# A change to a kernel

A Trainium2 kernel in raw Bass. Each change is traced through the code before it is run; then its result is given, and at the end why.

## The inputs

From the reference program:

~~~python
D_MODEL = 1024
BATCH = 1
SEQ = 512
DEPTH = 2
DEC_BATCH = 8
DEC_SEQ = 4
PAST_LEN = 2048
PAGE_SIZE = 128
HEAD_DIM = 64
A_HEADS = 4
B_HEADS = 6
C_HEADS = 6
A_W = A_HEADS * HEAD_DIM
B_W = B_HEADS * HEAD_DIM
C_W = C_HEADS * HEAD_DIM
MIX_W = A_W + B_W + C_W
CHUNK = 128
PATTERNS = ((128, 1), (512, 4), (2048, 16))
MAX_WINDOW = 2048
QBLK = 128
ROT_DIM = HEAD_DIM // 4
ROPE_THETA = 500000.0
CONV_W = 4
DELTA_CHUNK = 64
N_GROUPS = 4
EXP_PER_GROUP = 8
N_EXPERTS = N_GROUPS * EXP_PER_GROUP
TOP_K = 2
D_EXPERT = 256
MOE_TOKEN_BLOCK = 1024
EPS = 1e-6
PROJ_SIZES = (A_W, A_W, B_W, B_W, B_W, C_W, C_W, C_W, C_W, C_HEADS, C_HEADS)
PROJ_W = 2 * A_W + 3 * B_W + 4 * C_W + 2 * C_HEADS
kernel_name = 'hymba_gmlp_dilated_gdn_hmoe_step'
_drawn_inputs = setup_inputs
def setup_inputs(seed: int = 0) -> dict:
    key = jax.random.key(seed)
    ks = jax.random.split(key, 24)
    f32 = jnp.float32
    win_rows = min(MAX_WINDOW, PAST_LEN)
    def nrm(k, shape, scale):
        return jax.random.normal(k, shape, f32) * scale
    dt = jnp.exp(jax.random.uniform(ks[13], (DEPTH, C_HEADS), f32, math.log(1e-3), math.log(1e-1)))
    return {
        'x_prompt': nrm(ks[0], (BATCH, SEQ, D_MODEL), 1.0),
        'x_sample': nrm(ks[1], (DEC_BATCH, DEC_SEQ, D_MODEL), 1.0),
        'cache_win_k': nrm(ks[2], (DEPTH, DEC_BATCH, win_rows, B_HEADS, HEAD_DIM), 1.0),
        'cache_win_v': nrm(ks[3], (DEPTH, DEC_BATCH, win_rows, B_HEADS, HEAD_DIM), 1.0),
        'state_conv': nrm(ks[4], (DEPTH, DEC_BATCH, CONV_W - 1, 3 * C_W), 1.0),
        'state_delta': nrm(ks[5], (DEPTH, DEC_BATCH, C_HEADS, HEAD_DIM, HEAD_DIM), 0.1),
        'norm1_g': 1.0 + nrm(ks[6], (DEPTH, D_MODEL), 0.1),
        'w_in': nrm(ks[7], (DEPTH, D_MODEL, PROJ_W), D_MODEL ** -0.5),
        'a_vnorm_g': 1.0 + nrm(ks[8], (DEPTH, A_W), 0.1),
        'a_ws': nrm(ks[9], (DEPTH, A_HEADS, CHUNK, CHUNK), CHUNK ** -0.5),
        'a_bs': 1.0 + nrm(ks[10], (DEPTH, A_HEADS, CHUNK), 0.1),
        'c_conv_w': nrm(ks[11], (DEPTH, CONV_W, 3 * C_W), 0.5),
        'c_a_log': jnp.log(jax.random.uniform(ks[12], (DEPTH, C_HEADS), f32, 1.0, 16.0)),
        'c_dt_bias': dt + jnp.log(-jnp.expm1(-dt)),
        'c_norm_g': 1.0 + nrm(ks[14], (DEPTH, HEAD_DIM), 0.1),
        'w_out': nrm(ks[15], (DEPTH, MIX_W, D_MODEL), MIX_W ** -0.5),
        'norm2_g': 1.0 + nrm(ks[16], (DEPTH, D_MODEL), 0.1),
        'w_group': nrm(ks[17], (DEPTH, D_MODEL, N_GROUPS), D_MODEL ** -0.5),
        'w_router': nrm(ks[18], (DEPTH, D_MODEL, N_EXPERTS), D_MODEL ** -0.5),
        'w1': nrm(ks[19], (DEPTH, N_EXPERTS, D_MODEL, D_EXPERT), D_MODEL ** -0.5),
        'w3': nrm(ks[20], (DEPTH, N_EXPERTS, D_MODEL, D_EXPERT), D_MODEL ** -0.5),
        'w2': nrm(ks[21], (DEPTH, N_EXPERTS, D_EXPERT, D_MODEL), D_EXPERT ** -0.5),
        'final_g': 1.0 + nrm(ks[22], (D_MODEL,), 0.1),
    }
def setup_inputs(seed=0):
    import zlib
    import numpy as np
    out = dict(_drawn_inputs(seed))
    spreads = {}
    factors = {}
    for name, (base, spread) in spreads.items():
        noise = np.random.default_rng([zlib.crc32(name.encode()), seed]).standard_normal(out[name].shape)
        drawn = base * np.exp(spread * noise) if base else spread * noise
        out[name] = __import__('jax').numpy.asarray(drawn.astype(out[name].dtype))
    for name, factor in factors.items():
        out[name] = (out[name] * factor).astype(out[name].dtype)
    return out
~~~

## The kernel

This version passes the check below. Parts that the changes do not touch are left out, as marked.

~~~python
from contextlib import ExitStack
import numpy as np
import concourse.bass as bass
from concourse import mybir
F32 = mybir.dt.float32
U32 = mybir.dt.uint32
I32 = mybir.dt.int32
ALU = mybir.AluOpType
ACT = mybir.ActivationFunctionType
AX = mybir.AxisListType.X
DEPTH, D, SEQ, DB, DS, PAST = 2, 1024, 512, 8, 4, 2048
NP, KT = SEQ // 128, D // 128
# ... lines 13 to 15 left out
HD, AH, BH, CH = 64, 4, 6, 6
AW, BW, CW = AH * HD, BH * HD, CH * HD
# ... lines 18 to 36 left out
def constants():
# ... lines 38 to 42 left out
    t["ident"] = np.eye(128)
# ... lines 44 to 87 left out
        m = np.where(own, logmult(s[:, None] - (j % DS)[None, :], SCALE), NEG)
        new.append(m)
    sm = np.concatenate([sm] + new, 1)
    sm[r >= BH * DS] = 0.0
    t["smask"] = sm
    t["ownhead"] = (r // DS)[:, None] == np.arange(BH)[None, :]
    t["token16"] = (i // 32)[:, None] * DS + s[:, None] == np.arange(4 * DS)[None, :]
    inv = np.power(f(500000.0), (-np.arange(0, 16, 2, dtype=f) / f(16))).astype(f)
    pos = np.zeros((128, NT), f)
    for q in range(NP):
        pos[:, q] = 128 * q + i
    pos[:NS, NP] = PAST + j % DS
    ang = (pos[:, :, None] * inv[None, None, :]).astype(f)
    t["cos"] = np.cos(ang.astype(np.float64)).reshape(128, -1)
    t["sin"] = np.sin(ang.astype(np.float64)).reshape(128, -1)
    at, parts, n = {}, [], 0
    for k, v in t.items():
        v = np.asarray(v, f)
        at[k] = (n, v.shape[0], v.shape[1])
        full = np.zeros((128, v.shape[1]), f)
        full[: v.shape[0]] = v
        parts.append(full)
        n += v.shape[1]
    return np.ascontiguousarray(np.concatenate(parts, 1)), at
STEPS = BH * NP
OUT_ORDER = [NP] + list(range(NP))
# ... lines 114 to 119 stand in the diff
FIRST_KEYS = ([("kd", 0)], [("kd", 1)], [("kd", 2), ("kd", 3)], [("kr", 0), ("kr", 1)], [("kr", 2)], [("kr", 3)])
def beside(t, point):
    return [n for n in range(NSIDE) if SIDE_AT[n] == (t, point)]
def side_jobs(n):
    if n < 6:
        name, g = ("bq", "bk")[n % 2], n // 2
        return [(name, g), (name + "s", g)], []
    i = n - 6
    a = [("P", i - 2)] if 0 <= i - 2 < STEPS else []
    v = [("O", i - 3)] if 0 <= i - 3 < STEPS else []
    return a, v + ([("S", i)] if i < STEPS else [])
def schedule():
    a, v = [], []
    a.append(("tapsT",))
    for t in range(NT):
        v += [("norm1", t, 0), ("norm1", t, 1)]
    for i in range(NCT + 2):
        if i < NCT:
            a += ([("convR", i // 3)] if i % 3 == 0 else []) + [("convP", i), ("convS", i)]
        if i >= 2:
            v += [("qkvP", i - 2), ("qkvS", i - 2)]
    v += [("tail", i) for i in range(3)]
    for piece in "ABC":
        for t in range(NT):
            a += [(piece, t, 0), (piece, t, 1)]
    v += [("wsT",), ("rep",), ("ws4",)]
    v += [("gate", t) for t in range(NT)]
    for t in range(NT):
        def side(point, t=t):
            for n in beside(t, point):
                jobs = side_jobs(n)
                a.extend(jobs[0])
                v.extend(jobs[1])
        def first_keys(point, t=t):
            if t == NP:
                a.extend((name, 0, b, 0) for name, b in FIRST_KEYS[point])
        a += [("cg", t), ("D", t), ("DT", t), ("qT", t), ("bT", t)]
        v += [("kT", t)]
        if t < NP:
            side(0)
        first_keys(0)
        v += [("AA", t), ("AT0", t), ("AT1", t)]
        first_keys(1)
        a += [("N2", t)]
        v += [("N2T", t)]
        if t < NP:
# ... lines 166 to 183 stand in the diff
        a += [("wT", t, c) for c in range(2 if t < NP else 1)]
        v += [("qdT", t)]
        first_keys(3)
        first_keys(4)
        first_keys(5)
        if t < NP:
            side(10)
            for c in range(2):
                v += [("wS", t, c), ("S", t, c), ("o", t, c)]
                side(12 + 2 * c)
        else:
            v += [("wS4",), ("wST",), ("o4",)] + [("S4", g) for g in range(3)]
    for G in range(2):
        for g in range(3):
            if (G, g) != (0, 0):
                a += [("kd", G, b, g) for b in range(4)]
                a += [("kr", G, b, g) for b in range(4)]
        v += [("sd", G), ("sr", G), ("sn", G)]
        v += [("ov", 0)] if G else []
        v += [("pd", G), ("pr", G), ("pn", G)]
    v += [("oT", 0), ("ov", 1), ("oT", 1)]
    for t in range(NT):
        a += [("mixT", t, 0), ("mixT", t, 1)]
    for i, t in enumerate(OUT_ORDER):
        u = OUT_ORDER[i - 1]
# ... lines 209 to 221 left out
def build(nc, ins, outs, consts_at, h_rows, y_rows):
    c_dram = ins["consts"]
    ctx = ExitStack()
    with ctx:
        def sb(name, cols, dt=F32, rows=128):
            return ctx.enter_context(nc.sbuf_tensor(name, [rows, cols], dt))
# ... lines 228 to 232 left out
        ring = sb("ring", 3 * SLOT)
# ... lines 234 to 247 left out
        ident = const("ident")
        class Cut:
            def __init__(self, tensor, at=0):
                self.tensor, self.at = tensor, at
            def __call__(self, cols, rows=128):
                self.at += cols
                assert self.at <= self.tensor.shape[1], (self.at, self.tensor.shape)
                return self.tensor[0:rows, self.at - cols:self.at]
# ... lines 256 to 292 left out
        N_, NT_, U_, T_, Y_, aT_, kb_, rw_, qd_, kd_, N2_, N2T_ = (c1(CW) for _ in range(12))
# ... lines 294 to 296 left out
        A32_, A64_, N4_, N4T_ = (c2(CW) for _ in range(4))
# ... lines 298 to 329 left out
        ident_in = [ident[0:CAP, 0:CAP], ident[0:CAP, 0:CAP], ident[CAP:128, CAP:128]]
# ... lines 331 to 399 left out
        class Signals:
            def __init__(self, L):
# ... lines 402 to 407 left out
                self.vec_drained = signal("vec_drained")
# ... lines 409 to 452 left out
        V_AT = {k: i for i, k in enumerate(v_jobs)}
        assert len(A_AT) == len(a_jobs) and len(V_AT) == len(v_jobs)
# ... lines 455 to 572 left out
        def _(sp):
# ... lines 574 to 579 left out
            def used_up(n):
# ... lines 581 to 584 left out
                if n < 14:
# ... lines 586 to 588 left out
                    return s.vec_filled, V_AT[("ov", G)] + 1
                return s.vec_filled, V_AT[("out", n - 14, OUT_ORDER[-1])] + 1
# ... lines 591 to 599 left out
                sp.dma_start(state_rows[0:24, :], layer_of(ins["state_conv"], L).rearrange("b r c -> (b r) c")).then_inc(taps_loaded, 16)
                sp.dma_start(state_rows[24:28, :], layer_of(ins["c_conv_w"], L)).then_inc(taps_loaded, 16)
            def gain_load(L):
                sp.dma_start(g1, layer_of(ins["norm1_g"], L).rearrange("(p k) -> p k", k=KT)).then_inc(gain_loaded, 16)
            gain_load(0)
            conv_loads(0)
            stream(0, 0)
            sp.dma_start(consts[:, 128:NCONST], c_dram[:, 128:NCONST]).then_inc(consts_loaded, 16)
            for n in range(1, 3):
                stream(0, n)
            for L in range(DEPTH):
                s = of_layer[L]
                lay = {k: layer_of(ins[k], L) for k in ("norm2_g", "c_norm_g", "c_a_log", "c_dt_bias", "a_bs")}
                for dst, src in (
                                 (g2, lay["norm2_g"].rearrange("(p k) -> p k", k=KT)),
                                 (c_gain, lay["c_norm_g"][None, :].broadcast_to([128, HD])),
                                 (a_log, lay["c_a_log"][None, :].broadcast_to([128, CH])),
                                 (dt_bias, lay["c_dt_bias"][None, :].broadcast_to([128, CH]))):
                    sp.dma_start(dst, src).then_inc(params_loaded, 16)
                stream(L, 3)
                sp.wait_ge(s.vec_drained, V_AT[("tail", 2)] + 1)
                sp.dma_start(layer_of(outs["conv_prompt"], L).rearrange("b r c -> (b r) c"), tail_rows[0:3, :]).then_inc(tail_stored, 16)
                sp.dma_start(layer_of(outs["conv_sample"], L).rearrange("b r c -> (b r) c"), tail_rows[3:27, :]).then_inc(tail_stored, 16)
                sp.wait_ge(tail_stored, L * 32 + 32)
                sp.dma_start(ws_raw, layer_of(ins["a_ws"], L).rearrange("h p q -> p h q")).then_inc(mlp_params, 16)
                sp.dma_start(v_gain, layer_of(ins["a_vnorm_g"], L)[None, :].broadcast_to([128, AW])).then_inc(mlp_params, 16)
# ... lines 626 to 632 stand in the diff
                sp.wait_ge(pool_stored, (L + 1) * (16 * STORES))
                stream(L, 8)
                sp.wait_ge(s.vec_drained, V_AT[("S4", 2)] + 1)
                sp.dma_start(w_route[:, :, 0:NG], layer_of(ins["w_group"], L).rearrange("(p k) n -> p k n", k=KT)).then_inc(route_loaded, 16)
                sp.dma_start(w_route[:, :, NG:36], layer_of(ins["w_router"], L).rearrange("(p k) n -> p k n", k=KT)).then_inc(route_loaded, 16)
                sp.wait_ge(state_stored, L * 48 + 48)
                sp.wait_ge(s.norms_done, 1)
                for n in range(9, E_AT):
                    stream(L, n)
                def up_load(e):
                    for i, src in enumerate(expert_src(L, e)[0:2]):
                        sp.dma_start(up_home(e)[:, 2048 * i:2048 * (i + 1)], src).then_inc(up_full[e % PLACES], 16)
                def down_load(e):
                    for j, home in enumerate(down_home(e)):
                        if e == 5 and j == 1:
                            sp.wait_ge(s.vec_drained, V_AT[("list", 1)] + 1)
                        sp.dma_start(home, expert_src(L, e)[2][:, D * j:D * j + D]).then_inc(down_full[e % PLACES], 16)
                down_load(3)
                down_load(4)
                sp.wait_ge(*used_up(12))
                up_load(0)
                down_load(0)
                sp.wait_ge(s.mix_ready, 1)
                up_load(1)
                sp.wait_ge(s.act_filled, A_AT[("mixT", NT - 1, 1)] + 1)
                sp.wait_ge(pool_stored, (L + 1) * (16 * STORES))
# ... lines 659 to 665 left out
                sp.wait_ge(s.vec_filled, V_AT[("logit", OUT_ORDER[-1])] + 1)
# ... lines 667 to 703 left out
        def _(pool):
# ... lines 705 to 710 left out
            for L in range(DEPTH):
# ... lines 712 to 727 left out
                pool.wait_ge(s.vec_drained, V_AT[("S", NP - 1, 1)] + 1)
# ... lines 729 to 735 left out
                pool.wait_ge(s.vec_drained, V_AT[("list", 1)] + 1)
# ... lines 737 to 756 left out
        def _(act):
            steps = [0]
            roots, asked = [0], [0]
            def get(label):
                act.wait_ge(s.act_filled, A_AT[label] + 1)
                return a_bank(A_AT[label])
# ... lines 763 to 766 left out
            def enter(L):
                for t in range(NT + 1):
# ... lines 769 to 776 left out
                    if t >= 1:
# ... lines 778 to 780 left out
                        if L < DEPTH:
                            if u >= 2:
                                act.wait_ge(of_layer[L].vec_filled, V_AT[("norm1", u - 2, 1)] + 1)
# ... lines 784 to 786 left out
            for L in range(DEPTH):
# ... lines 788 to 792 left out
                for i in range(NCT + 1):
# ... lines 794 to 812 left out
                    if i >= 1:
                        j = i - 1
                        act.wait_ge(s.conv_done, j + 1)
                        if j >= 2:
                            act.wait_ge(s.vec_filled, V_AT[("qkvS", j - 2)] + 1)
# ... lines 818 to 854 left out
                def side(t, point):
                    for n in beside(t, point):
# ... lines 857 to 870 left out
                        if 0 <= j < STEPS:
                            keys = 128 * (j % NP + 1)
                            bank = get(("P", j))
                            if j >= 2:
                                act.wait_ge(s.vec_filled, V_AT[("O", j - 2)] + 1)
                            act.activation(probT[j % 2][:, 0:keys], bank[:, 0:keys], ACT.Copy).then_inc(s.act_drained, 1)
                def first_keys(point):
                    for name, b in FIRST_KEYS[point]:
                        bank = get((name, 0, b, 0))
                        dst, cols = (keys_d[b], 384) if name == "kd" else (keys_r[b], 512)
                        act.activation(dst, bank[:, 0:cols], ACT.Copy).then_inc(s.act_drained, 1)
                for t in range(NT):
# ... lines 883 to 889 left out
                    for label, dst in (("D", E_), ("DT", ET_)):
                        bank = get((label, t))
                        act.activation(dst[0:r, 0:CH * w], bank[0:r, 0:CH * w], ACT.Exp).then_inc(s.act_drained, 1)
                    kq = KQ_[:, 0:6 * r].rearrange("p (g m n) -> p g m n", g=3, m=2)
                    for label, m in (("qT", 1), ("bT", 0)):
                        bank = get((label, t))
# ... lines 896 to 899 left out
                    def out(label, dst, n=CW, rr=r):
                        bank = get(label)
# ... lines 902 to 904 left out
                    out(("N2", t), N2_, CH * w)
                    if t < NP:
                        side(t, 2)
                        out(("N4", t), N4_)
                        side(t, 3)
                        out(("N8", t), N2_)
                        side(t, 4)
                        side(t, 5)
                        for m, b in enumerate((32, 64)):
                            out(("T", t, b), T_)
                            out(("Y", t, b), Y_)
# ... lines 916 to 922 left out
                    else:
                        first_keys(2)
                        bank = get(("wT", t, 0))
                        for hh in range(2):
                            p = slice(64 * hh, 64 * hh + 64)
# ... lines 928 to 931 left out
                act.wait_ge(s.vec_drained, V_AT[("S4", 2)] + 1)
                for g in range(3):
                    act.dma_start(layer_of(outs["delta_sample"], L)[:, 2 * g:2 * g + 2].rearrange("b h k v -> (h k) b v"), state_tile(g)).then_inc(state_stored, 16)
                for G in range(2):
                    for g in range(3):
# ... lines 937 to 939 left out
                        for i, (name, dst, cols) in enumerate((("kd", keys_d, 384), ("kr", keys_r, 512))):
                            if g >= 1:
                                act.wait_ge(s.keys_used, 4 * G + 2 * (g - 1) + i + 1)
                            elif G == 1:
                                act.wait_ge(s.vec_filled, V_AT[(("sd", "sr")[i], 0)] + 1)
                            for b in range(4):
                                bank = get((name, G, b, g))
                                act.activation(dst[b], bank[:, 0:cols], ACT.Copy).then_inc(s.act_drained, 1)
# ... lines 948 to 961 left out
                for i, t in enumerate(OUT_ORDER):
                    r = ROWS[t]
                    act.wait_ge(s.vec_drained, V_AT[("out", 1, t)] + 1)
# ... lines 965 to 991 left out
                hidden_out(0)
                for e in range(NE):
                    if e + 1 < NE:
                        silu(e + 1)
                    result_out(e)
                    if e + 1 < NE:
                        hidden_out(e + 1)
                over = act.value_load(idx_cnt[0:1, 0:1], min_val=0, max_val=NTOK)
                with act.If(over > CAP):
                    with act.Fori(0, NE) as e:
                        for f in range(2):
                            act.wait_ge(s.fb_up, e * 2 + (f + 1))
                            act.activation(fb_act[:, f, 0:SEQ], psum[2 * f][:, :], ACT.Silu)
                            act.activation(fb_act[:, f, SEQ:NTOK], psum[4 + f][:, 0:NS], ACT.Silu).then_inc(s.fb_silu, 1)
            enter(DEPTH)
        def delta_tile(pe, s, t, job, after, tr, side, keys):
            r, w = ROWS[t], (64 if t < NP else NS)
            chunks = [0, 64] if t < NP else [0]
            prompt = t < NP
            LE, GT = (const("le"), const("gt")) if prompt else (const("le4"), const("gt4"))
            def each(label, lhs, rhs, n=w, of_heads=range(CH)):
                bank, done = job(label)
                for h in of_heads:
                    for c in chunks:
                        mm = pe.matmul(bank[c:c + w, n * h:n * h + n], lhs(h, c), rhs(h, c), start=True, stop=True)
# ... lines 1017 to 1022 stand in the diff
            mm = pe.matmul(bank[0:r, 0:CH], LE, g, start=True, stop=True)
            pe.matmul(bank[0:r, CH:2 * CH], GT, g, start=True, stop=True)
            if prompt:
                for c in range(2):
                    mm = pe.matmul(bank[:, 12 + 6 * c:18 + 6 * c], const(f"ch{c}"), g, start=True, stop=True)
            else:
                mm = pe.matmul(bank[:, 12:60], const("ones")[0:r, :], gt4_[0:r, :], start=True, stop=True)
            mm.then_inc(done, 1)
            bank, done = job(("D", t))
            pe.matmul(bank[0:r, 0:CH * w], LE, N2_[0:r, 0:CH * w], start=True, stop=True).then_inc(done, 1)
            bank, done = job(("DT", t))
            pe.matmul(bank[0:r, 0:CH * w], GT, N2T_[0:r, 0:CH * w], start=True, stop=True).then_inc(done, 1)
            for label, src in (("qT", qkv[0:r, t, 0:CW]), ("kT", qkv[0:r, t, CW:2 * CW]), ("bT", kb_[0:r])):
                bank, done = job((label, t))
                for gg in range(3):
                    mm = tr(bank[:, r * gg:r * gg + r], src[:, 128 * gg:128 * gg + 128])
                mm.then_inc(done, 1)
            side(0)
            after(("kT", t))
            after(("bT", t))
            kq = KQ_[:, 0:6 * r].rearrange("p (g m n) -> p g m n", g=3, m=2)
            def kTc(h, c):
                return KZ_[:, h, c:c + w]
            def kqc(h, c, m):
                return kq[:, h // 2, m, c:c + w]
            keys(0)
            each(("AA", t), lambda h, c: kqc(h, c, 0), kTc)
            for i, hs in enumerate((range(0, 4), range(4, 6))):
                bank, done = job((f"AT{i}", t))
                for h in hs:
                    for c in chunks:
                        mm = pe.matmul(bank[c:c + w, 2 * w * (h - hs[0]):2 * w * (h - hs[0] + 1)].rearrange("p (m n) -> p m n", m=2),
                                       kTc(h, c), kqc(h, c, slice(0, 2)), start=True, stop=True)
                mm.then_inc(done, 1)
            keys(1)
            pe.wait_ge(s.delta_w, 2 * t + 2)
            each(("N2", t), of(NT_), of(N_))
            each(("N2T", t), of(N_), of(NT_))
            side(2)
            after(("N2", t))
            after(("N2T", t))
# ... lines 1064 to 1091 stand in the diff
                bank, done = job(("wT", t, ci))
                for h in range(CH):
                    mm = pe.matmul(bank[64 * (h % 2):64 * (h % 2) + 64, w * (h // 2):w * (h // 2) + w],
                                   rw_[c:c + w, 64 * h:64 * h + 64], U_[c:c + w, w * h:w * h + w], start=True, stop=True)
                mm.then_inc(done, 1)
            bank, done = job(("qdT", t))
            for gg in range(3):
                mm = tr(bank[:, r * gg:r * gg + r], qd_[0:r, 128 * gg:128 * gg + 128])
            mm.then_inc(done, 1)
            side(10)
            keys(3)
            after(("qdT", t))
            after(("wT", t, len(chunks) - 1))
            if prompt:
                for ci, c in enumerate(chunks):
                    def state_of(h):
                        return state[:, 64 * h:64 * h + 64]
                    bank, done = job(("wS", t, ci))
                    for h in range(CH):
                        mm = pe.matmul(bank[c:c + 64, 64 * h:64 * h + 64],
                                       ET_[:, 128 * (h // 2) + c:128 * (h // 2) + c + 64],
                                       state_of(h), start=True, stop=True)
                    mm.then_inc(done, 1)
                    o_bank, o_done = job(("o", t, ci))
                    for h in range(CH):
                        pe.matmul(o_bank[c:c + 64, 64 * h:64 * h + 64], KQ_[:, 128 * (h // 2) + c:128 * (h // 2) + c + 64],
                                  state_of(h), start=h == 0, stop=False)
                    after(("wS", t, ci))
# ... lines 1120 to 1129 left out
                    after(("S", t, ci))
# ... lines 1131 to 1140 left out
            after(("wS4",))
# ... lines 1142 to 1151 left out
            for g in range(3):
                pe.wait_ge(s.expand_ready, g + 1)
                bank, done = job(("S4", g))
                for m in range(2):
                    rows = slice(NS * m, NS * m + NS)
# ... lines 1157 to 1159 left out
        def _(pe):
            def job(label):
                if label in A_AT:
                    n = A_AT[label]
                    if n >= 4:
                        pe.wait_ge(s.act_drained, n - 3)
                    return a_bank(n), s.act_filled
                n = V_AT[label]
                if n >= 4:
                    pe.wait_ge(s.vec_drained, n - 3)
                return v_bank(n), s.vec_filled
            def after(label):
                if label in A_AT:
                    pe.wait_ge(s.act_drained, A_AT[label] + 1)
                else:
                    pe.wait_ge(s.vec_drained, V_AT[label] + 1)
            def arrived(L, n):
                pe.wait_ge(slot_full[HOME[n]], L * SLOT_TOTAL[HOME[n]] + full_at[n])
            def tr(out, in_, start=True):
                r = in_.shape[0]
                return pe.transpose(out, in_, ident[0:r, 0:r])
            def ringv(n, at, cols, k=KT):
                base = HOME[n] * SLOT + at
                return ring[:, base:base + k * cols].rearrange("p (k n) -> p k n", k=k)
            pe.wait_ge(ident_loaded, 16)
            for L in range(DEPTH):
                s = of_layer[L]
                if L:
                    pe.wait_ge(of_layer[L - 1].act_drained, A0 + 2 * NE)
                    pe.wait_ge(of_layer[L - 1].vec_drained, V0 + 2 * NE)
# ... lines 1190 to 1203 left out
                after(("norm1", NT - 1, 1))
# ... lines 1205 to 1213 left out
                for i in range(NCT + 2):
                    if i < NCT:
# ... lines 1216 to 1225 left out
                        if i % 3 == 0:
                            after(("convR", n))
# ... lines 1228 to 1244 left out
                def spatial_gating():
# ... lines 1246 to 1250 left out
                    after(("wsT",))
# ... lines 1252 to 1255 left out
                    after(("rep",))
# ... lines 1257 to 1260 left out
                    after(("ws4",))
# ... lines 1262 to 1288 left out
                def side(t, point):
                    for n in beside(t, point):
# ... lines 1291 to 1307 left out
                        if 0 <= j < STEPS:
                            h, u = divmod(j, NP)
                            after(("P", j))
# ... lines 1311 to 1316 left out
                        if j < STEPS:
                            h, u = divmod(j, NP)
                            p0_, g = 64 * (h % 2), h // 2
                            if j == 0:
                                after(("bks", 2))
# ... lines 1322 to 1345 left out
                for t in range(NT):
                    delta_tile(pe, s, t, job, after, tr, lambda point, t=t: side(t, point) if t < NP else None,
                               lambda point, t=t: first_keys(point) if t == NP else None)
                def scores(G, score, name, g):
                    after(("kr" if name == "sr" else "kd", G, 3, g))
                    if (name, g) == ("sd", 0):
                        if G == 0:
                            pe.wait_ge(s.qblk_ready, 1)
                        for label in ("sd", "sr", "sn"):
                            score[label] = job((label, G))[0]
# ... lines 1356 to 1371 left out
                def values(G):
                    after(("pn", G))
# ... lines 1374 to 1388 left out
                def own_across(G):
                    after(("ov", G))
# ... lines 1391 to 1425 left out
                after(("mixT", NT - 1, 1))
# ... lines 1427 to 1444 left out
                def logits(i):
                    t = OUT_ORDER[i]
                    r = ROWS[t]
                    after(("norm2", t, 1))
# ... lines 1449 to 1498 left out
                def rows_across(e):
                    pe.wait_ge(rows_loaded[e % 3], L * (16 * per_buffer[e % 3]) + 16 * (e // 3 + 1))
                    pe.wait_ge(s.vec_drained, V0 + 2 * e - 3)
# ... lines 1502 to 1505 left out
                def up(e):
                    w13 = up_home(e).rearrange("p (w k f j) -> p w k f j", w=2, k=KT, j=2)
                    pe.wait_ge(up_full[e % PLACES], 32 * (L * per_place[e % PLACES] + e // PLACES + 1))
                    pe.wait_ge(s.vec_drained, V0 + 2 * e + 1)
# ... lines 1510 to 1515 left out
                def hidden_across(e):
                    pe.wait_ge(s.vec_drained, V0 + 2 * e + 2)
                    pe.wait_ge(s.act_drained, A0 + 2 * e - 3)
                    pe.transpose(a_bank(A0 + 2 * e)[:, 0:128], hid[e % 2], ident).then_inc(s.act_filled, 1)
# ... lines 1520 to 1542 left out
                with pe.If(over > CAP):
                    pe.wait_ge(s.act_drained, A0 + 2 * NE)
                    pe.wait_ge(s.vec_drained, V0 + 2 * NE)
# ... lines 1546 to 1576 left out
        def delta_names(t):
            r, w = ROWS[t], (64 if t < NP else NS)
            prompt = t < NP
            m = ("gtc", "lec", "idc", "nlow16", "nup16") if prompt else ("gt4", "le4", "ident", "nlow4", "nup4")
            q, k, v = (qkv[0:r, t, CW * i:CW * i + CW] for i in range(3))
            return r, w, prompt, [const(n)[0:r, 0:w] for n in m], q, k, v, CH * w
        def delta_prepare(dve, s, t, then):
            r, w, prompt, masks, q, k, v, ew = delta_names(t)
# ... lines 1585 to 1588 left out
        def decay_prepare(dve, s, t, then):
            r, w, prompt, (gtc, lec, idc, nlow, nup), q, k, v, ew = delta_names(t)
            if not prompt:
# ... lines 1592 to 1594 left out
            dve.tensor_tensor(hd(N2_[0:r, 0:ew]), mid(gtc, CH), gb, ALU.mult).then_inc(s.delta_in, 1)
# ... lines 1596 to 1602 left out
        def gated(dve, s, t, then):
# ... lines 1604 to 1607 left out
            ins = dve.tensor_reduce(o_ss[0:r, t, :], hd(Sg_[0:r, :]), AX, ALU.add)
# ... lines 1609 to 1612 left out
        def heads_normed(dve, s, then, inv_root):
            dve.wait_ge(s.norms_done, 1)
            then(dve.tensor_scalar(o_ss, o_ss, 1.0 / HD, EPS, ALU.mult, ALU.add))
# ... lines 1616 to 1620 left out
        def delta_vec(dve, s, t, then, get, kept, side):
            r, w, prompt, (gtc, lec, idc, nlow, nup), q, k, v, ew = delta_names(t)
# ... lines 1623 to 1628 left out
            for hh in range(2):
                p = slice(64 * hh, 64 * hh + 64)
# ... lines 1631 to 1636 left out
            low = get(("AA", t))
            dve.tensor_tensor(N_[0:r, 0:ew], N_[0:r, 0:ew], low[0:r, 0:ew], ALU.mult)
            parts = []
            for i, (h0, h1) in enumerate(((0, 4), (4, 6))):
                bank = get((f"AT{i}", t))
                pair = bank[0:r, 0:2 * w * (h1 - h0)].rearrange("p (h m n) -> p h m n", h=h1 - h0, m=2)
                parts.append((h0, h1, pair))
                nt = hd(NT_[0:r, 0:ew])[:, h0:h1, :]
                ins = dve.tensor_tensor(nt, nt, pair[:, :, 0, :], ALU.mult)
            ins.then_inc(s.delta_w, 1)
            dve.wait_ge(s.delta_w, 2 * t + 2)
            dve.tensor_tensor(hd(U_[0:r, 0:ew]), hd(NT_[0:r, 0:ew]), mid(idc, CH), ALU.add)
            A = hd(T_[0:r, 0:ew])
            if prompt:
                kept(dve.tensor_tensor(T_[0:r, 0:ew], low[0:r, 0:ew], E_[0:r, 0:ew], ALU.mult))
            else:
                dve.sem_inc(s.vec_drained, 1)
            for i, (h0, h1, pair) in enumerate(parts):
                e = hd(ET_[0:r, 0:ew])[:, h0:h1, :]
                kept(dve.tensor_tensor(hd(aT_[0:r, 0:ew])[:, h0:h1, :], pair[:, :, 1, :], e, ALU.mult))
            if not prompt:
                dve.wait_ge(s.vec_drained, V_AT[("AT1", t)] + 1)
                dve.memset(ET_, 0.0)
            def copy(label, dst):
                bank = get(label)
                kept(dve.tensor_copy(dst, bank[0:dst.shape[0], 0:dst.shape[1]]), label)
# ... lines 1663 to 1668 stand in the diff
                dve.tensor_tensor(hd(A32_), A, mid(const("low32"), CH), ALU.mult)
                dve.tensor_tensor(hd(A64_), A, mid(const("low64"), CH), ALU.mult)
# ... lines 1671 to 1686 stand in the diff
                        delta_prepare(dve, s, t + 1, then)
# ... lines 1688 to 1694 stand in the diff
            copy(("u", t), E_[0:r])
            if prompt:
                copy(("qdT", t), KQ_[:, 0:CW])
                side(10)
                for ci in range(2):
                    c = slice(64 * ci, 64 * ci + 64)
                    bank = get(("wS", t, ci))
                    kept(dve.tensor_tensor(N_[c, :], E_[c, :], bank[c, 0:CW], ALU.subtract))
                    then(dve.tensor_tensor(hd(Sg_), hd(state), inner(ex_cg[:, 12 + 6 * ci:18 + 6 * ci], 64), ALU.mult))
                    bank = get(("S", t, ci))
                    for hh in range(2):
                        p = slice(64 * hh, 64 * hh + 64)
                        ins = dve.tensor_tensor(hd(state[p, :])[:, hh::2, :], hd(Sg_[p, :])[:, hh::2, :], hd(bank[p, 0:CW])[:, hh::2, :], ALU.add)
                    kept(ins, ("S", t, ci))
                    bank = get(("o", t, ci))
                    kept(dve.tensor_copy(O_[c, :], bank[c, 0:CW]))
                    side(12 + 2 * ci)
            else:
                bank = get(("qdT", t))
                for hh in range(2):
                    p = slice(64 * hh, 64 * hh + 64)
                    ins = dve.tensor_copy(hd(ET_[p], 3)[:, :, 64 * hh + NS:64 * hh + 2 * NS], hd(bank[p, 0:3 * NS], 3))
                kept(ins)
                for m in range(2):
                    dve.tensor_copy(KD2_[NS * m:NS * m + NS, :].rearrange("p (g v) -> p g v", g=3),
                                    kd_[0:NS, :].rearrange("p (g m v) -> p g m v", g=3, m=2)[:, :, m, :])
# ... lines 1721 to 1732 left out
                for m in range(2):
                    one = [x.rearrange("p (g m v) -> p g m v", g=3, m=2)[:, :, m, :] for x in (E_[0:NS], bank[0:NS, 0:CW])]
                    ins = dve.tensor_tensor(NN_[NS * m:NS * m + NS].rearrange("p (g v) -> p g v", g=3), one[0], one[1], ALU.subtract)
                then(ins)
                dve.tensor_tensor(N_[0:NS, :], E_[0:NS, :], bank[0:NS, 0:CW], ALU.subtract).then_inc(s.delta_state, 1)
# ... lines 1738 to 1746 left out
                kept(dve.tensor_tensor(O_[0:NS, :], O_[0:NS, :], bank[0:NS, 0:CW], ALU.add))
                for g in range(3):
                    bank = get(("S4", g))
                    s4 = S4_[:, 512 * g:512 * g + 512]
                    kept(dve.tensor_tensor(s4, s4, bank[:, :], ALU.add))
                dve.wait_ge(s.vec_drained, V_AT[("S4", 2)] + 1)
# ... lines 1753 to 1757 left out
        def route_masks(dve, s, g, then):
# ... lines 1759 to 1771 left out
            dve.tensor_tensor(glog[:, ts, 0:NG], logit[:, ts, 0:NG], inner(ga[:, ts], NG), ALU.subtract).then_inc(s.route_asked, 1)
            then(dve.tensor_tensor(em[:, ts, :], mid(const("group"), n), inner(gi[:, ts], NE), ALU.not_equal))
            then(dve.scalar_tensor_tensor(el[:, ts, :], em[:, ts, :], NEG, logit[:, ts, NG:36], ALU.mult, ALU.add))
            eight(el)
            dve.tensor_tensor(p1[:, ts], top[:, ts, 1], top[:, ts, 0], ALU.subtract).then_inc(s.route_asked, 1)
# ... lines 1777 to 1780 left out
            dve.tensor_tensor(msum[:, ts, :], m2[:, 0, ts, :], m2[:, 1, ts, :], ALU.add).then_inc(s.msum_ready, 1)
# ... lines 1782 to 1785 left out
            if g == 0:
                then(dve.tensor_tensor(before_sum, msum[:, 1, :], msum[:, 2, :], ALU.add))
                dve.tensor_tensor(before_sum[0:NS], before_sum[0:NS], msum[0:NS, 0, :], ALU.add).then_inc(s.masks_ready, 1)
            else:
                dve.sem_inc(s.masks_ready, 1)
        def route_rows(dve, s, g, then, get, kept):
# ... lines 1792 to 1800 left out
            for k in range(2):
                ins = dve.tensor_reduce(r2[:, k, ts], em2[:, k, ts, :], AX, ALU.add)
# ... lines 1803 to 1806 left out
        def route_list(dve, s, g, get, kept):
            bank = get(("list", g))
            if g == 0:
                kept(dve.tensor_scalar(listed, bank[:, 0:NE], float(NOBODY), None, ALU.add))
            else:
                kept(dve.tensor_tensor(list_x, listed, bank[:, 0:NE], ALU.add), ("list", g))
                dve.tensor_scalar(list_y, list_x, 2.0, const("ch1")[:, 0:1], ALU.mult, ALU.add).then_inc(s.list_ready, 1)
        def route_weights(dve, s, g, then):
# ... lines 1815 to 1819 left out
            then(dve.tensor_reduce(ga[:, ts], glog[:, ts, 0:NG], AX, ALU.add))
            dve.tensor_scalar(o2[:, :, ts], r2[:, :, ts], float(CAP), None, ALU.is_ge)
            dve.reciprocal(ga[:, ts], ga[:, ts])
            then(dve.tensor_scalar(p0[:, ts], p1[:, ts], 1.0, None, ALU.add))
# ... lines 1824 to 1827 left out
            dve.tensor_tensor(w2_[:, :, ts], p2[:, :, ts], f2[:, :, ts], ALU.subtract)
# ... lines 1829 to 1831 left out
            then(dve.tensor_tensor(over_gate[:, ts, :], em2[:, 0, ts, :], em2[:, 1, ts, :], ALU.add))
        @block.vector
        def _(dve):
# ... lines 1835 to 1839 left out
            def get(label):
                dve.wait_ge(s.vec_filled, V_AT[label] + 1)
                return v_bank(V_AT[label])
            def kept(ins, label=None):
                ins.then_inc(s.vec_drained, 1)
                if label is not None:
                    dve.wait_ge(s.vec_drained, V_AT[label] + 1)
# ... lines 1847 to 1854 left out
            def joined(L, t):
                r = ROWS[t]
                for k in range(2):
# ... lines 1858 to 1860 left out
                    ins = dve.scalar_tensor_tensor(x[0:r, t, :], got[j][0:r, :], w, x[0:r, t, :], ALU.mult, ALU.add)
# ... lines 1862 to 1865 left out
            def asked_root(L, t):
                one = rstd[:, t:t + 1]
                dve.wait_ge(row_squared, L * NT + t + 1)
                step_done(dve.tensor_scalar(one, ssq[:, t:t + 1], 1.0 / D, EPS, ALU.mult, ALU.add))
# ... lines 1870 to 1881 left out
            groups = ((128, slice(0, NP), NP), (NS, slice(NP, NT), 1))
            for L in range(DEPTH):
                s = of_layer[L]
                steps, roots = [0], [0]
                def gained(label, t, h, gain):
                    bank = get(label)
# ... lines 1888 to 1903 left out
                for i in range(NCT + 2):
                    if i < NCT:
# ... lines 1906 to 1910 left out
                        for j in range(1, 4):
                            ins = dve.scalar_tensor_tensor(a[:, 0:n], c[:, j:j + n], taps[:, i, 24 + j:25 + j], a[:, 0:n], ALU.mult, ALU.add)
# ... lines 1913 to 1926 left out
                for t in range(NT):
# ... lines 1928 to 1931 left out
                    then(dve.tensor_reduce(l2[0:r, t, :], hd(sq, 12), AX, ALU.add))
                then(dve.tensor_scalar(l2, l2, EPS, None, ALU.add))
# ... lines 1934 to 1940 left out
                then(dve.tensor_scalar(beta, beta, 1.0, None, ALU.add))
                then(dve.reciprocal(beta, beta))
                then(dve.tensor_tensor(soft, gates[:, :, CH:2 * CH], mid(dt_bias, NT), ALU.add))
                dve.scalar_tensor_tensor(decay, soft, -1.0, soft, ALU.mult, ALU.max).then_inc(s.gate_asked, 1)
                dve.wait_ge(s.gate_got, 2)
                then(dve.scalar_tensor_tensor(soft, soft, 0.0, decay, ALU.max, ALU.add))
                then(dve.scalar_tensor_tensor(decay, soft, -1.0, mid(a_log, NT), ALU.mult, ALU.mult))
                dve.wait_ge(mlp_params, L * 48 + 48)
                for r, ts, n in groups:
                    v = proj[0:r, ts, AV:AV + AW]
                    mean, var, sq = ln_mean[0:r, ts], ln_var[0:r, ts], ln_sq[0:r, 0:n, :]
                    then(dve.tensor_reduce(mean, v, AX, ALU.add))
                    then(dve.tensor_scalar(mean, mean, 1.0 / AW, None, ALU.mult))
                    then(dve.tensor_tensor(v, v, inner(mean, AW), ALU.subtract))
                    then(dve.tensor_tensor(sq, v, v, ALU.mult))
                    then(dve.tensor_reduce(var, sq, AX, ALU.add))
                then(dve.tensor_scalar(ln_var, ln_var, 1.0 / AW, EPS, ALU.mult, ALU.add))
# ... lines 1958 to 1973 left out
                for t in range(NT):
# ... lines 1975 to 1977 left out
                    for h in range(AH):
                        u = proj[0:r, t, AU + 64 * h:AU + 64 * h + 64]
                        ins = dve.scalar_tensor_tensor(u, bank[0:r, 64 * h:64 * h + 64], bias[0:r, h:h + 1], u, ALU.add, ALU.mult)
                    kept(ins)
                dve.wait_ge(s.act_drained, A_AT[("B", NT - 1, 1)] + 1)
                for r, ts, n in groups:
                    for t in range(ts.start, ts.stop):
# ... lines 1985 to 1993 left out
                        dve.tensor_tensor(x1, tt[0], tt[1], ALU.subtract)
                        ins = dve.tensor_tensor(x2, tt[2], tt[3], ALU.add)
# ... lines 1996 to 2002 left out
                def side(t, point):
                    for n in beside(t, point):
# ... lines 2005 to 2012 left out
                        if 0 <= j < STEPS:
# ... lines 2014 to 2018 left out
                            kept(dve.tensor_tensor_reduce(prob[j % 2][:, 0:keys], bank[:, 0:keys], const("pmask")[:, 384 - 128 * u:512],
                                                          SCALE, -3e38, ALU.add, ALU.max, a_max[:, j:j + 1]), ("S", j))
# ... lines 2021 to 2031 left out
                for G in range(2):
# ... lines 2033 to 2035 left out
                    for i, (name, c, cols) in enumerate((("sd", 0, 384), ("sr", 384, 512), ("sn", 896, 32))):
                        bank = get((name, G))
                        mask = const("smask")[:, c:c + cols] if i < 2 else const("smask")[:, 896 + 32 * G:928 + 32 * G]
                        kept(dve.tensor_tensor_reduce(sprob[G][:, c:c + cols], bank[:, 0:cols], mask, SCALE, -3e38, ALU.add, ALU.max,
# ... lines 2040 to 2047 left out
                    for name, dst, rr, cols in (("pd", spd[G], 128, 128 * FAR), ("pr", spr[G], 128, 512), ("pn", spn[G], NS, 128)):
                        bank = get((name, G))
                        kept(dve.tensor_copy(dst[0:rr, 0:cols], bank[0:rr, 0:cols]))
# ... lines 2051 to 2053 left out
                dve.wait_ge(s.vec_drained, V_AT[("oT", 1)] + 1)
# ... lines 2055 to 2059 left out
                def added(t, c):
                    bank = get(("out", c, t))
                    if t == NP:
                        for q in range(4):
                            xs = x[0:NS, NP, 512 * c + 128 * q:512 * c + 128 * q + 128]
                            ins = dve.tensor_tensor(xs, xs, bank[NS * q:NS * q + NS, 0:128], ALU.add)
# ... lines 2066 to 2068 left out
                    kept(dve.tensor_tensor(xs, xs, bank[0:ROWS[t], :], ALU.add))
                def scaled(i):
# ... lines 2071 to 2074 left out
                    then(dve.tensor_scalar(one, ssq[:, t:t + 1], 1.0 / D, EPS, ALU.mult, ALU.add))
# ... lines 2076 to 2084 left out
                for i, t in enumerate(OUT_ORDER):
                    if i == NT - 1:
                        dve.wait_ge(s.vec_drained, V_AT[("logit", OUT_ORDER[i - 2])] + 1)
# ... lines 2088 to 2105 left out
                dve.wait_ge(s.vec_drained, V_AT[("logit", OUT_ORDER[NT - 1])] + 1)
# ... lines 2107 to 2110 left out
                for e in range(NE):
                    dve.wait_ge(s.vec_filled, V0 + 2 * e + 1)
                    dve.tensor_tensor(rowsT[e % 2].rearrange("p (k n) -> p k n", k=KT),
                                      v_bank(V0 + 2 * e)[:, :].rearrange("p (k n) -> p k n", k=KT), inner(g2, CAP), ALU.mult).then_inc(s.vec_drained, 1)
                    dve.wait_ge(s.act_gated, e + 1)
                    dve.tensor_tensor(hid[e % 2], gate_act[e % 2], v_bank(V0 + 2 * e + 1)[:, 128:256], ALU.mult).then_inc(s.vec_drained, 1)
                over = dve.value_load(idx_cnt[0:1, 0:1], min_val=0, max_val=NTOK)
                with dve.If(over > CAP):
# ... lines 2119 to 2127 left out
                    with dve.Fori(0, NE) as e:
# ... lines 2129 to 2133 left out
                        for t in range(NT):
                            r = ROWS[t]
                            dve.wait_ge(s.fb_down, e * NT + (NT + t + 1))
                            for c in range(2):
                                xs = x[0:r, t, 512 * c:512 * c + 512]
                                ins = dve.scalar_tensor_tensor(xs, psum[6 + c][0:r, :], over_gate[0:r, place(t), bass.ds(e, 1)], xs, ALU.mult, ALU.add)
# ... lines 2140 to 2168 left out
~~~

## The check

Each version is built for the chip and then run in the instruction-level simulator with its race detector on. The run must end, and the outputs must be finite and agree with the reference within bounds. A version can fail by a data race, a semaphore race, a deadlock, NaN or inf, wrong values, a read of memory that it has not written, or a refusal by the build. The simulator fills memory that was never written with NaN and refuses most reads of bytes that still belong to an earlier tile.

## Change 1, to the kernel above

~~~diff
--- before.py
+++ after.py
@@ -114,6 +114,8 @@
 BATCHES = (slice(0, NT - 2), slice(NT - 2, NT))
 def place(t):
     return OUT_ORDER.index(t)
+HALVES = (0, 1)
+HEADS_OF = (range(0, CH // 2), range(CH // 2, CH))
 NSIDE = 6 + STEPS + 3
 SIDE_AT = [(t, point) for t in range(NP) for point in (0, 2, 3, 4, 5, 6, 8, 10, 12) if t == NP - 1 or point != 4]
 assert len(SIDE_AT) == NSIDE
@@ -166,18 +168,18 @@
             side(2)
             a += [("N4", t)]
             v += [("N4T", t)]
-        v += [("M1", t)]
+        v += [("M1", t, i) for i in HALVES] if t < NP else [("M1", t)]
         if t < NP:
             side(3)
             a += [("N8", t)]
-            v += [("M2", t)]
+            v += [("M2", t, i) for i in HALVES]
             side(4)
-            v += [("M3", t)]
+            v += [("M3", t, i) for i in HALVES]
             side(5)
             for m, b in enumerate((32, 64)):
                 a += [("T", t, b), ("Y", t, b)]
                 side(6 + 2 * m)
-                v += [("X", t, b)]
+                v += [("X", t, b, i) for i in HALVES]
                 side(7 + 2 * m)
         first_keys(2)
         v += [("u", t)]
@@ -626,7 +628,7 @@
                 sp.dma_start(bias_p, lay["a_bs"].rearrange("h p -> p h"), allow_slow_non_contiguous=True).then_inc(mlp_params, 16)
                 for n in range(4, 8):
                     stream(L, n)
-                sp.wait_ge(s.vec_drained, V_AT[("X", NP - 1, 64)] + 1)
+                sp.wait_ge(s.vec_drained, V_AT[("X", NP - 1, 64, 1)] + 1)
                 for g in range(3):
                     sp.dma_start(state_tile(g), layer_of(ins["state_delta"], L)[:, 2 * g:2 * g + 2].rearrange("b h k v -> (h k) b v")).then_inc(state_loaded, 16)
                 sp.wait_ge(s.vec_filled, V_AT[("O", STEPS - 1)] + 1)
@@ -1017,6 +1019,19 @@
                 mm.then_inc(done, 1)
             def of(buf):
                 return lambda h, c: buf[c:c + w, w * h:w * h + w]
+            def by_halves(label, lhs, rhs, behind=None):
+                for i in HALVES:
+                    if behind is not None:
+                        after(behind + (i,))
+                    each(label + (i,), lhs, rhs, of_heads=HEADS_OF[i])
+            def across(label, lhs, rhs, behind):
+                bank, done = job(label)
+                for i in HALVES:
+                    after(behind + (i,))
+                    for h in HEADS_OF[i]:
+                        for c in chunks:
+                            mm = pe.matmul(bank[c:c + w, w * h:w * h + w], lhs(h, c), rhs(h, c), start=True, stop=True)
+                mm.then_inc(done, 1)
             pe.wait_ge(s.delta_in, 3 * t + 3)
             bank, done = job(("cg", t))
             g = decay[0:r, t, :]
@@ -1064,28 +1079,32 @@
             if prompt:
                 each(("N4", t), of(N2T_), of(N2_))
                 each(("N4T", t), of(N2_), of(N2T_))
-            each(("M1", t), of(N2_), of(U_))
+            if prompt:
+                by_halves(("M1", t), of(N2_), of(U_))
+            else:
+                each(("M1", t), of(N2_), of(U_))
             side(3)
             keys(2)
-            after(("M1", t))
+            if not prompt:
+                after(("M1", t))
             if prompt:
                 after(("N4", t))
                 each(("N8", t), of(N4T_), of(N4_))
-                each(("M2", t), of(N4_), of(U_))
+                by_halves(("M2", t), of(N4_), of(U_), ("M1", t))
                 side(4)
-                after(("M2", t))
                 after(("N8", t))
-                each(("M3", t), of(N2_), of(U_))
+                by_halves(("M3", t), of(N2_), of(U_), ("M2", t))
                 side(5)
-                after(("M3", t))
+                behind = ("M3", t)
                 for b, A in ((32, A32_), (64, A64_)):
-                    each(("T", t, b), of(U_), lambda h, c: ident[c:c + w, c:c + w])
+                    across(("T", t, b), of(U_), lambda h, c: ident[c:c + w, c:c + w], behind)
                     each(("Y", t, b), of(A), of(U_))
                     side(b // 16 + 4)
                     after(("Y", t, b))
-                    each(("X", t, b), of(T_), of(Y_))
+                    by_halves(("X", t, b), of(T_), of(Y_))
                     side(b // 16 + 5)
-                    after(("X", t, b))
+                    behind = ("X", t, b)
+                after(behind + (1,))
             pe.wait_ge(s.delta_w, 2 * t + 2)
             each(("u", t), of(U_), lambda h, c: qkv[c:c + w, t, 2 * CW + 64 * h:2 * CW + 64 * h + 64], n=64)
             for ci, c in enumerate(chunks):
@@ -1663,6 +1682,11 @@
             def more(label, op=ALU.add):
                 bank = get(label)
                 kept(dve.tensor_tensor(U_[0:r, 0:ew], U_[0:r, 0:ew], bank[0:r, 0:ew], op), label)
+            def more_halves(label, op=ALU.add):
+                for i in HALVES:
+                    bank = get(label + (i,))
+                    cols = slice(w * HEADS_OF[i].start, w * HEADS_OF[i].stop)
+                    kept(dve.tensor_tensor(U_[0:r, cols], U_[0:r, cols], bank[0:r, cols], op), label + (i,))
             copy(("N2T", t), N2T_[0:r, 0:ew])
             dve.tensor_tensor(hd(aT_[0:r, 0:ew]), hd(aT_[0:r, 0:ew]), mid(lec, CH), ALU.mult)
             if prompt:
@@ -1671,16 +1695,19 @@
             side(2)
             if prompt:
                 copy(("N4T", t), N4T_)
-            more(("M1", t))
+            if prompt:
+                more_halves(("M1", t))
+            else:
+                more(("M1", t))
             side(3)
             if prompt:
-                more(("M2", t))
+                more_halves(("M2", t))
                 side(4)
                 if t:
                     gated(dve, s, t - 1, then)
                 else:
                     gate_gains(dve, s, then)
-                more(("M3", t))
+                more_halves(("M3", t))
                 side(5)
                 for m, b in enumerate((32, 64)):
                     if m == 0:
@@ -1688,7 +1715,7 @@
                     side(6 + 2 * m)
                     if m == 1:
                         decay_prepare(dve, s, t + 1, then)
-                    more(("X", t, b), ALU.subtract)
+                    more_halves(("X", t, b), ALU.subtract)
                     side(7 + 2 * m)
             else:
                 gated(dve, s, t - 1, then)
~~~

### Trace

1. The hunks, in order.
 - Constants: `HALVES = (0, 1)` and `HEADS_OF` (heads 0-2 and 3-5) are added.
 - `schedule()`: for t < NP, `M1`, `M2`, `M3` and `X` become two V jobs each. V indices shift, as do the V banks and `vec_drained` counts.
 - SP: the wait before the `state_tile` loads names `("X", NP - 1, 64, 1)`.
 - PE helpers: `by_halves` gives two jobs with an optional wait before each. `across` gives one job with a wait before each group of heads.
 - PE body: prompt tiles use the helpers. `after(("M1", t))` becomes sample-only, and `after(("M2", t))`, `after(("M3", t))` and `after(("X", t, b))` are replaced.
 - DVE: `more_halves` updates `U_` by 192-column halves (w = 64), and the call sites change to match.

2. Job order. The schedule gives V: `N4T`, `M1` 0, `M1` 1, side(3), `M2` 0, `M2` 1, side(4), `M3` 0, `M3` 1, side(5), and for b = 32 side(6), `X` 0, `X` 1. PE issues `each(("N4T", t)...)`, `by_halves(("M1", t)...)`, `side(3)`, `N8`, `by_halves(("M2", t)...)`, in the same order. DVE runs `copy(("N4T", t), N4T_)`, `more_halves(("M1", t))`, `side(3)`, `more_halves(("M2", t))`. A jobs keep their order. Each new V label has one fill (`mm.then_inc(done, 1)` per `each` call) and one drain (`kept(...)`), so the cumulative counts agree. The sample tile keeps `("M1", t)` in all three places. Every label resolves.

3. Columns and banks. Half 0 covers `U_[:, 0:192]` and half 1 covers `U_[:, 192:384]`. `each` writes `bank[c:c + w, n * h:n * h + n]` with n = 64, so heads 3-5 land at 192:384, which are the columns that `more_halves` reads. Both halves lie within one 512-word bank, and each DVE operation has a single PSUM input, which is legal. Successive V jobs get different banks, and `pe.wait_ge(s.vec_drained, n - 3)` guards reuse after four. No shape or bank fault appears.

4. Does DVE overwrite `U_` under a matmul? `M1` 0 reads only heads 0-2 of `U_`. DVE updates those columns after `get(("M1", t, 0))`, while PE may be reading heads 3-5 for `M1` 1. The column sets are disjoint. `M2` 0 waits for `("M1", t, 0)` drained and reads columns 0:192, while DVE may be writing 192:384 for `M1` 1. `M3` 0 waits on `("M2", t, 0)` in the same manner. This closes with `after(behind + (i,))`, since the increment sits on the DVE write itself.

5. `across` for `T`, b = 32. Heads 0-2 follow `after(("M3", t, 0))` and heads 3-5 follow `after(("M3", t, 1))`, and the increment sits on the last matmul. The Trainium skill (TensorE) states that matmuls complete in program order, so one increment on the last is enough. `Y` then reads all of `U_`, after both waits. `X` 0 follows `after(("Y", t, b))`, which is the later of the two ACT drains, so `T_` and `Y_` are both written. DVE changes `U_` for `X` 0 only once `X` 0 has filled, and `T` and `Y` precede it on PE. For b = 64 `behind` is `("X", t, 32)`, and after the loop `after(behind + (1,))` guards `u`. This part is ordered.

6. Which accesses did the removed `after(("M1", t))` guard? It stood before `N8`, and `vec_drained >= V_AT[M1] + 1` also implied that the earlier `N4T` drain had happened. Now the prompt path is `by_halves(("M1", t)...)`, `side(3)`, `keys(2)`, `after(("N4", t))`, `each(("N8", t), of(N4T_), of(N4_))`. The operand `N4_` is written by ACT and covered by `after(("N4", t))`. The operand `N4T_` is written by DVE in `copy(("N4T", t), N4T_)`, whose signal is `vec_drained`. What still orders that write before `N8` reads it?

7. Bank-reuse waits, with m the index of `("M1", t, 1)`. At t = 0 the V order is `AT1` = m-4, `N2T` = m-3, `N4T` = m-2, `M1` 0 = m-1, `M1` 1 = m. The job call for m waits for `vec_drained >= m - 3`, so drains through index m-4, which is `AT1`. The `N4T` drain needs `vec_drained >= m - 1`. The preceding `after(("N2T", t))` reaches only m-2. None of these covers `N4T_`. The wait on `("M1", t, 0)` comes inside `by_halves(("M2", ...))`, after the `N8` matmuls.

8. Does side(3) cover it? `SIDE_AT` for t = 0 holds points 0, 2, 3, 5, 6, 8, 10, 12 as n = 0..7, since point 4 exists only at t = 3. Point 3 at t = 0 is n = 2. `side_jobs(2)` returns `[("bq", 1), ("bqs", 1)], []`, so A jobs only and no V job. Their job calls wait on `act_drained`. The `j`-indexed parts with `after(("P", j))` need j >= 0, while here i = 2 - 6 is negative. `keys(2)` acts only at t == NP.
 The body for the `bq` and `bqs` jobs is left out (1291 to 1307). Those jobs are transposes into A banks, and nothing printed connects them to the `N4T` drain.

9. Middle and last prompt tiles. (1, 3) is n = 10, i = 4, with `P` 2, `O` 1, `S` 4. V indices are `O` = m+1 and `S` = m+2, and the job call for `S` waits for `vec_drained >= m - 1`, which is exactly the `N4T` drain. (2, 3) is n = 18 and (3, 3) is n = 26, i = 20, both with `O` and `S`. These tiles are covered by accident of the bank wait, and tile 0 alone lacks it.

10. Could an ACT wait give a transitive order at t = 0? With `N4` = a, `bq` = a+1, `bqs` = a+2 and `N8` = a+3, the job call for `N8` waits `act_drained >= a`, and `after(("N4", 0))` raises that to a+1. ACT's `out(("N4", t), N4_)` gets a PSUM bank that PE filled before `N4T`, so its completion says nothing about DVE. Part of `out` is left out (902 to 904), but its printed purpose is to drain into `N4_`. No edge from DVE's `N4T` copy to `N8` appears there.

11. Is the window real? After `N2T`, DVE runs the `aT_` multiply and the products into `A32_` and `A64_`, each over 384 columns, before it copies `N4T`. PE meanwhile has twelve small `M1` matmuls and the `bq` side work. PE can reach `N8` before the copy has finished, or while it runs. On any schedule the write and the read stay unordered. At tile 0 a value read early would also be stale or unwritten scratch, a further consequence of the same missing edge.

12. Remaining places. `M3` reads `N2_` after `after(("N8", t))`. ACT writes `N2_` after `N8` fills, behind `M1` on PE. `M2` reads `N4_`, already covered. `A32_` and `A64_` are written by DVE before the `M1` updates, so `after(("M3", t, 1))` covers them. The SP wait on `("X", NP - 1, 64, 1)` names the last half. No cycle forms, since every wait inside the halves is on an earlier job.

13. Weighing. The half-by-half handling of `U_` holds. The fault is the lost cover of `N4T_` at t = 0: `N8` on PE reads what DVE writes, with only the ACT drain waited for. It rests on printed counts, apart from the unseen `bq` side body. The forecast is a race between the `N4T_` copy and the `N8` matmul in the first tile of layer 0.

Verdict before the run: it fails with a data race (chance of passing: 10 in 100).

### Result

The version failed with a data race.

~~~text
RaceCondition: Single-core race (core 0)
READ(ring) without proper synchronization with prior op WRITE(ring) which is DVE instruction #198, but this READ is only synchronized with DVE instructions through #194.
Prior Instruction I-13240 : DVE TensorCopy wait:S[vec_filled_0]>=45 out=[dt.float32@ring_set+13440:[[18432, 128], [1, 384]]] in=[dt.float32@bank4_set:[[512, 128], [1, 384]]]  update:S[vec_drained_0]++1
Current Instruction I-4306 :  PE Matmult wait:S[act_drained_0]>=62 out=[dt.float32@bank1_set:[[512, 64], [1, 64]]] in=[dt.float32@ring_set+13056:[[18432, 64], [1, 64]], dt.float32@ring_set+13440:[[18432, 64], [1, 64]]] start_tensor_calc=True stop_tensor_calc=True tile_size=(64, 64) tile_position=(0, 0) 
~~~

## Trying a fix

Step 6 found it. DVE #198, waiting `vec_filled_0` >= 45, is the `N4T` copy at `ring` 13440; the PE Matmult, waiting `act_drained_0` >= 62, is `N8` reading it, ordered only through #194. The repair must supply the `N4T` drain before `N8`, without restoring the wait on both `M1` halves.

~~~diff
--- before.py
+++ after.py
@@ -1090,4 +1090,5 @@
             if prompt:
                 after(("N4", t))
+                after(("N4T", t))
                 each(("N8", t), of(N4T_), of(N4_))
                 by_halves(("M2", t), of(N4_), of(U_), ("M1", t))
~~~

`after(("N4T", t))` waits for `vec_drained` to reach 45 at tile 0, the increment carried by the copy itself, so the write precedes every `N8` read. No count or space changes. DVE makes that copy before it needs `M1`, and `N4T` is already filled, so no cycle forms. `M2`, `M3` and `T` keep their own waits on `U_`, and `Y` follows those of `T`. The remaining risk is a second fault in left-out side work that leaned on a removed wait; it looks small. Chance of passing: 90 in 100.

The patched version passed the check.

The run confirms that `after(("N4T", t))` closes the reported race and that no second fault was hidden behind it in the simulator; the patched version was not run on a chip. The patch cures the fault, since the wait counts the copy's own increment. It bars only the overlap of `N8` with that copy, which was the race itself, and keeps the split of `M1`, `M2`, `M3` and `X`. The printed code shows no other place to mend.

## Why change 1 failed

Engines order only through semaphores; that rule is the Trainium skill's (architecture overview). In the passing kernel, `after(("M1", t))` protected the read of `N4T_`: DVE drains its jobs in order on one cumulative counter, so a wait for the `M1` drain also implied the earlier copy. A chip could be harmed too: `N8` may read stale bytes. That outcome is not run.

The trace in hindsight. The forecast was right, and the pass of the patched version bears out its one missing edge. Steps 6 to 8 decided it, and they hold. Step 9's arithmetic also recounts, with `S` waiting for `m - 1`. Step 8 left the `bq` body unseen and step 10 read the purpose of `out` past its left-out lines; the failing run settles both doubts. Step 11's stale value stays not run, since the checker stopped at the race.

To carry over. When a wait on a shared cumulative counter is removed or moved past another operation, list every earlier job it implied, and check each operand of the operations it no longer precedes, trip by trip, since side work may restore the order in some trips only.
